# A change to a kernel

A Trainium2 kernel in raw Bass. Each change is traced through the code before it is run; then its result is given, and at the end why.

## The inputs

From the reference program:

~~~python
D_MODEL = 1024
BATCH = 1
SEQ = 256
DEPTH = 2
N_MIXERS = 2
N_POOL_LAYERS = (DEPTH + 1) // 2
N_MLA_LAYERS = DEPTH // 2
POOL_WINDOWS = (2, 4, 8, 16)
N_POOL_GROUPS = len(POOL_WINDOWS)
POOL_GROUP = D_MODEL // N_POOL_GROUPS
N_HEADS = D_MODEL // 128
QK_NOPE_DIM = 128
QK_ROPE_DIM = 64
V_HEAD_DIM = 128
Q_LORA_RANK = 3 * D_MODEL // 8
KV_LORA_RANK = D_MODEL // 8
QK_HEAD_DIM = QK_NOPE_DIM + QK_ROPE_DIM
ROPE_THETA = 10000.0
Q_BLOCK = 128
D_FF = ((8 * D_MODEL // 3 + 255) // 256) * 256
RMS_EPS = 1e-6
DEPTH_2 = 1
MEM_LEN = 256
NSA_HEADS = 8
NSA_KV_HEADS = 2
NSA_HEAD_DIM = 64
NSA_REP = NSA_HEADS // NSA_KV_HEADS
CMP_BLOCK = 32
CMP_STRIDE = 16
SEL_BLOCK = 64
N_SELECT = 16
WINDOW = 512
NSA_WIDTH = NSA_HEADS * NSA_HEAD_DIM
KV_WIDTH = NSA_KV_HEADS * NSA_HEAD_DIM
GMLP_WIDTH = 256
GMLP_GROUPS = 4
GMLP_CHUNK = 128
CONV_WIDTH = 256
CONV_TAPS = 31
MIX_WIDTH = NSA_WIDTH + GMLP_WIDTH + CONV_WIDTH
IN_WIDTH = sum(IN_SPLITS)
XATTN_HEADS = 4
D_FF_2 = 2816
def setup_inputs(seed=0):
    out = dict(first_inputs(seed))
    for name, value in second_inputs(seed + 1).items():
        if name != "x":
            out[name + "_2"] = value
    return out
def setup_inputs(seed=0):
    import zlib
    import numpy as np
    out = dict(_drawn_inputs(seed))
    spreads = {}
    factors = {'norm_mix': 2.823,
     'norm_ffn': 2.699,
     'pool_scale': 2.942,
     'mla_q_norm': 8.0,
     'mla_kv_norm': 8.0,
     'mix_norm_g_2': 3.068,
     'gmlp_ln_g_2': 8.0,
     'gmlp_ln_b_2': 8.0,
     'gmlp_bs_2': 8.0,
     'conv_dw_b_2': 3.306,
     'conv_ln_g_2': 5.937,
     'conv_ln_b_2': 7.751,
     'mix_out_g_2': 3.68,
     'xattn_norm_g_2': 8.0,
     'mem_norm_g_2': 8.0,
     'ffn_norm_g_2': 4.936,
     'ffn_dw_b_2': 5.005,
     'final_norm_g_2': 2.894}
    for name, (base, spread) in spreads.items():
        noise = np.random.default_rng([zlib.crc32(name.encode()), seed]).standard_normal(out[name].shape)
        drawn = base * np.exp(spread * noise) if base else spread * noise
        out[name] = __import__('jax').numpy.asarray(drawn.astype(out[name].dtype))
    for name, factor in factors.items():
        out[name] = (out[name] * factor).astype(out[name].dtype)
    return out
~~~

## The kernel

This version passes the check below. Parts that the changes do not touch are left out, as marked.

~~~python
from contextlib import ExitStack
import numpy as np
import concourse.bass as bass
from concourse import mybir
F32 = mybir.dt.float32
F32R = mybir.dt.float32r
I32 = mybir.dt.int32
ACT = mybir.ActivationFunctionType
ALU = mybir.AluOpType
AX = mybir.AxisListType
P = 128
SEQ = 256
NT = SEQ // P
# ... lines 14 to 47 left out
TAPS = 31
# ... lines 49 to 56 left out
POOL_TAPS = 18
VECTOR_TAPS = [(k, 0) for k in range(TAPS)] + [(k, 1) for k in range(POOL_TAPS, TAPS)]
# ... lines 59 to 64 left out
C_CDW = 78
# ... lines 66 to 107 left out
def weight_blocks(w):
# ... lines 109 to 161 left out
    cols("z_u", win, zg, GW)
# ... lines 163 to 172 left out
def build(nc, w, consts, bands, out):
    blocks = weight_blocks(w)
    names = [b[0] for b in blocks]
    at = {name: names.index(name) for name in names}
# ... lines 177 to 180 left out
    out_dram = out.rearrange("b (t p) d -> p (b t) d", p=P)
    def gate_up(layer):
        if layer < 2:
            return (w["ffn_w_gate"][layer], w["ffn_w_up"][layer])
        return (w["ffn_w_up_2"][0][:, 0:FF], w["ffn_w_up_2"][0][:, FF:2 * FF])
    def down_rows(layer):
        return w["ffn_w_down"][layer] if layer < 2 else w["ffn_w_down_2"][0]
    with ExitStack() as ctx:
        def sb(name, shape, dt=F32):
            return ctx.enter_context(nc.sbuf_tensor(name, shape, dt))
        def sem(name):
            return ctx.enter_context(nc.semaphore(name))
        raw = [sb(f"raw{s}", [P, 2048]) for s in range(3)]
        wh = [sb(f"wh{s}", [P, 2048], F32R) for s in range(3)]
        wl = [sb(f"wl{s}", [P, 2048], F32R) for s in range(3)]
        xt = sb("x_tok", [P, NT, D])
        xhl = sb("xhl", [P, 2, KD, SEQ], F32R)
        xh, xl = xhl[:, 0, :, :], xhl[:, 1, :, :]
        mh = sb("mh", [P, KD, SEQ], F32R)
        ml = sb("ml", [P, KD, SEQ], F32R)
        km = sb("k_mem", [P, KD, SEQ])
        vm = sb("v_mem", [P, NT, D])
        ksw = sb("ksw", [P, GROUPS, 2, SEQ])
        s2 = [sb(f"s2_{g}", [P, HALF]) for g in range(GROUPS)]
        identr = sb("identr", [P, P], F32R)
        maskr = sb("maskr", [P, P], F32R)
        con = sb("con", [P, NCONST])
        col = sb("col", [P, NCOLS])
        gain = sb("gain", [P, D])
        junk = sb("junk", [P, HALF])
        tapped = sb("tapped", [P, SEQ])
        ss = sb("ss", [P, 16, NT, 2])
        st1 = sb("st1", [P, 16, NT])
        st2 = sb("st2", [P, 16, NT])
        rstd = sb("rstd", [P, 16, NT])
        mhalf = sb("mhalf", [P, 16])
        cs = sb("cs", [P, NT, ROPE])
        sn = sb("sn", [P, NT, ROPE])
        base = nc.sbuf_base
        REGION = 58688
        ctx.enter_context(nc.sbuf_tensor("region", [P, REGION // 4], F32))
        base = (base + 31) // 32 * 32
        cursor = [0]
        def at_(name, shape, dt=F32, off=None):
            if off is not None:
                cursor[0] = off
            n = 4
            for d in shape[1:]:
                n *= d
            t = nc.alloc_sbuf_tensor_at(name, shape, dt, offset=base + cursor[0])
            cursor[0] += (n + 31) // 32 * 32
            assert cursor[0] <= REGION - 32, (name, cursor[0])
            return t
        memt = at_("mem_tok", [P, NT, D], off=0)
        band = at_("band", [P, NPOOL])
        bandr = at_("bandr", [P, NPOOL])
        pscale = at_("pscale", [P, D])
        prow = [at_(f"prow{i}", [P, P]) for i in range(4)]
        posi = at_("posi", [P, NT], I32)
        posf = at_("posf", [P, NT])
        ang = at_("ang", [P, NT, ROPE // 2])
        kk = at_("kk", [P, NT, ROPE // 2])
        r0 = at_("r0", [P, NT, ROPE // 2])
        r1 = at_("r1", [P, NT, ROPE // 2])
        draw = [at_(f"draw{s}", [P, D], off=(0 if s == 0 else None)) for s in range(3)]
        dh = [at_(f"dh{s}", [P, D], F32R) for s in range(3)]
        dl = [at_(f"dl{s}", [P, D], F32R) for s in range(3)]
        th = [at_(f"th{s}", [P, SEQ]) for s in range(3)]
        pr = [at_(f"pr{s}", [P, SEQ]) for s in range(3)]
        ga = at_("ga", [P, SEQ])
        cg = [at_(f"cg{s}", [P, SEQ]) for s in range(3)]
        cu = [at_(f"cu{s}", [P, SEQ]) for s in range(3)]
        gs = at_("gs", [P, SEQ])
        us = at_("us", [P, SEQ])
        hh = [at_(f"hh{s}", [P, SEQ], F32R) for s in range(3)]
        hl = [at_(f"hl{s}", [P, SEQ], F32R) for s in range(3)]
        XN = 9 * D * 4
        xn = at_("xn", [P, NT, D], off=XN)
        ds = at_("ds", [P, NT, MLA_DOWN], off=0)
        qn = at_("qn", [P, HEADS, SEQ])
        qr = at_("qr", [P, NT, HEADS * ROPE])
        qrt = at_("qrt", [P, HEADS // 2, SEQ])
        kn = at_("kn", [P, HEADS, SEQ])
        vv = at_("vv", [P, NT, HEADS * P])
        kr = at_("kr", [P, NT, 3 * ROPE])
        krt = at_("krt", [P, 2, SEQ])
        ra = at_("ra", [P, HEADS * ROPE])
        rb = at_("rb", [P, HEADS * ROPE])
        sc = [at_(f"sc{s}", [P, 3 * P]) for s in range(2)]
        pt = [at_(f"pt{s}", [P, 3 * P]) for s in range(2)]
        stat = at_("stat", [P, HEADS, 4, NT])
        mst = at_("mst", [P, 4, 2, NT])
        qt = at_("qt", [P, REP, SEQ], off=0)
        kvc = at_("kvc", [P, 2, SEQ])
        vsw = at_("vsw", [P, NT, 2 * P])
        x4 = at_("x4", [P, 2, GROUPS, SEQ])
        fl = at_("fl", [P, 2, CMP_KT, GROUPS, NCMP])
        cw1 = at_("cw1", [P, 2, CMP_KT, DH])
        cw2 = at_("cw2", [DH, 2, DH])
        hg = at_("hg", [DH, 4, 2 * GROUPS * NCMP])
        kcm = at_("kcm", [P, GROUPS, NCMP])
        hvr = at_("hvr", [DH, NSA_HEADS * NCMP])
# ... lines 283 to 288 stand in the diff
        yn = at_("yn", [P, NT, D], off=XN)
        e1 = at_("e1", [P, HALF])
        e2 = at_("e2", [P, HALF])
        e3 = at_("e3", [P, HALF])
        wst = at_("wst", [P, GG, P])
        bsc = at_("bsc", [P, GG])
        lng = at_("lng", [P, 2, 2, GW])
        p2 = [gain[:, g * HALF:(g + 1) * HALF] for g in range(GROUPS)]
        nst = at_("nst", [P, 4, NT, 2, NSA_HEADS])
        lst = at_("lst", [P, 80])
        x4_flat = x4[:, :, :, :].rearrange("p a g s -> p (a g s)")
        vg, uu = [x4_flat[:, i * HALF:(i + 1) * HALF].rearrange("p (t c) -> p t c", t=NT) for i in range(2)]
        pct = kvc[:, 0, :]
        ws = acc2[:, :]
        cm = [cw1[:, 0, :, :].rearrange("p k d -> p (k d)")[:, 240 * i:240 * i + 240] for i in range(4)]
        qx = at_("qx", [P, KD, SEQ], off=0)
        sx = [at_(f"sx{s}", [P, NT, SEQ]) for s in range(2)]
        px = [at_(f"px{s}", [P, NT, SEQ]) for s in range(2)]
        xst = at_("xst", [P, XHEADS, 4, NT])
        bank = [ctx.enter_context(nc.psum_tensor(f"bank{i}", [P, HALF], F32)) for i in range(8)]
        raw_full = [sem(f"raw_full{s}") for s in range(3)]
        hi_done, lo_done, block_used = sem("hi_done"), sem("lo_done"), sem("block_used")
        d_full = [sem(f"d_full{s}") for s in range(3)]
        d_hi, d_lo, down_done = sem("d_hi"), sem("d_lo"), sem("down_done")
        tanh_done, gated, prod_done = sem("tanh_done"), sem("gated"), sem("prod_done")
        gate_done, gate_sum, up_sum = sem("gate_done"), sem("gate_sum"), sem("up_sum")
        h_hi, h_ready = sem("h_hi"), sem("h_ready")
        conv_in, conv_tap = sem("conv_in"), sem("conv_tap")
        x_loaded, con_loaded, band_loaded = sem("x_loaded"), sem("con_loaded"), sem("band_loaded")
        mem_loaded, rows_loaded, pscale_loaded = sem("mem_loaded"), sem("rows_loaded"), sem("pscale_loaded")
        late_rows_loaded = sem("late_rows_loaded")
        gain_loaded, pos_loaded = sem("gain_loaded"), sem("pos_loaded")
        last_gain_loaded = sem("last_gain_loaded")
        tapped_done = sem("tapped_done")
        cols_t, cols_done, taps_halved = sem("cols_t"), sem("cols_done"), sem("taps_halved")
        pool_scaled = sem("pool_scaled")
        sq_done, rstd_done = sem("sq_done"), sem("rstd_done")
        res_done, xn_done = sem("res_done"), sem("xn_done")
        t_done, t_hi, t_lo = sem("t_done"), sem("t_hi"), sem("t_lo")
        bank_sum = sem("bank_sum")
        gained = sem("gained")
        mem_out = sem("mem_out")
        region_free = sem("region_free")
        scaled = sem("scaled")
        rope_a, rope_s = sem("rope_a"), sem("rope_s")
        ds_out, mla_sq, mla_rs, mla_scaled = sem("ds_out"), sem("mla_sq"), sem("mla_rs"), sem("mla_scaled")
        cq_t, cq_hi, cq_lo = sem("cq_t"), sem("cq_hi"), sem("cq_lo")
        kr_done, kr_t, kr_out = sem("kr_done"), sem("kr_t"), sem("kr_out")
        qk_mm, qk_out = sem("qk_mm"), sem("qk_out")
        v_mm, v_out = sem("v_mm"), sem("v_out")
# ... lines 339 to 343 left out
        z_ws, ws_loaded, ws_cut = sem("z_ws"), sem("ws_loaded"), sem("ws_cut")
        hc_done, cv_tap, cv_tap_pool = sem("hc_done"), sem("cv_tap"), sem("cv_tap_pool")
# ... lines 346 to 356 left out
        o_cmp, comp_in = sem("o_cmp"), sem("comp_in")
# ... lines 358 to 457 left out
        def _(act):
# ... lines 459 to 499 left out
            def after(name):
                hi(at[name] + 3)
# ... lines 502 to 705 left out
            def gelu_square(i):
                act.wait_ge(block_used, at[("z_v", "z_u")[i]] + 1)
                act.wait_ge(*((hc_done, 1) if i == 0 else (gz_d, 3)))
                act.activation(e1[:, :], bank[3][:, :], ACT.Square).then_inc(gz_a, 1)
            def gelu_tanh(i):
                act.wait_ge(gz_d, 3 * i + 2)
                act.activation(e1[:, :], e2[:, :], ACT.Tanh, scale=GELU_S).then_inc(gz_a, 1)
            nsa_exp(0, 0)
            act.wait_ge(block_used, at["z_vsw"] + 1)
            act.activation(vsw[:, :, :].rearrange("p a s -> p (a s)"), bank[7][:, :], ACT.Copy).then_inc(z_out, 1)
            after("z_vsw")
            nsa_exp(0, 1)
            act.wait_ge(block_used, at["z_gl"] + 1)
            act.activation(glf[:, :], bank[3][0:24, 0:SEQ], ACT.Tanh, scale=0.5).then_inc(gl_a, 1)
            after("z_gl")
            act.wait_ge(block_used, at["z_kcvc"] + 1)
            act.activation(kvc[:, :, :].rearrange("p a s -> p (a s)"), bank[2][:, :], ACT.Copy).then_inc(z_out, 1)
            nsa_pt(0, 0)
            nsa_exp(1, 0)
            after("z_kcvc")
            nsa_pt(0, 1)
            nsa_exp(1, 1)
            gelu_square(0)
            nsa_pt(1, 0)
            gelu_tanh(0)
            nsa_exp(2, 0)
            after("z_v")
            nsa_pt(1, 1)
            nsa_exp(2, 1)
            act.wait_ge(cmp_mm, 1)
            hs = bank[2][0:DH, 0:60]
            act.activation(hg[:, 0, :], hs, ACT.Square).then_inc(cmp_a, 1)
            act.wait_ge(cmp_d, 2)
            act.activation(hg[:, 1, :], hg[:, 2, :], ACT.Tanh, scale=GELU_S).then_inc(cmp_a, 1)
            nsa_pt(2, 0)
            nsa_exp(3, 0)
            gelu_square(1)
# ... lines 743 to 755 stand in the diff
                                   accum_out=lst[:, 32 + 2 * s + t:33 + 2 * s + t]).then_inc(y_sq, 1)
            nsa_pt(3, 0)
            nsa_exp(4, 0)
            nsa_pt(3, 1)
            nsa_exp(4, 1)
            act.wait_ge(cm_e, 1)
            act.activation(cm[1], cm[0], ACT.Exp, scale=NSA_SCALE).then_inc(cm_e, 1)
            nsa_pt(4, 0)
            nsa_exp(5, 0)
            act.wait_ge(gy_done, GG)
            y_squares(1, 512, 768)
            mem_block(6)
            nsa_pt(4, 1)
            nsa_exp(5, 1)
            act.wait_ge(pc_t, NT)
# ... lines 771 to 781 stand in the diff
                act.wait_ge(y_nsa, t + 1)
                act.activation(junk_for(y_sq, 5 + t, HALF), yn[:, t, 0:HALF], ACT.Square,
                               accum_out=lst[:, 32 + t:33 + t]).then_inc(y_sq, 1)
            split_t(6, xh, C_MOUT, 4, range(4), 4)
            after("mem7")
            for i in WOUT_ORDER[:3]:
                after(f"wout{i}")
            squares(7, xt, res_done, 17)
            split_t(7, xh, C_XN, 0)
            after(f"wout{WOUT_ORDER[3]}")
            def x_q(h):
                act.wait_ge(block_used, at[f"xq{h}"] + 1)
                act.activation(qx[:, 2 * h:2 * h + 2, :].rearrange("p a s -> p (a s)"), bank[QUERY_BANK[h]][:, :], ACT.Copy) \
                   .then_inc(q_out, 1)
                if h < 2:
                    after(f"xq{h}")
            def x_exp(h):
                act.wait_ge(a_max, h + 1)
                for t in range(NT):
                    act.activation(sx[h % 2][:, t, :], bank[4 + h % 2][:, t * SEQ:(t + 1) * SEQ], ACT.Exp, scale=XSCALE,
                                   bias=xst[:, h, 1, t:t + 1], accum_out=xst[:, h, 2, t:t + 1]) \
                       .then_inc(a_exp, 1)
            def x_pt(h):
                act.wait_ge(a_t, h + 1)
                if h >= 2:
                    act.wait_ge(ao_mm, h - 1)
                act.activation(px[h % 2][:, :, :].rearrange("p a s -> p (a s)"), bank[6][:, :], ACT.Copy) \
                   .then_inc(a_out, 1)
            def x_o(h):
                act.wait_ge(ao_mm, h + 1)
                act.activation(mh[:, 2 * h:2 * h + 2, :].rearrange("p a s -> p (a s)"), bank[7][:, :], ACT.Copy) \
                   .then_inc(ao_hi, 1)
            x_q(0)
            x_q(1)
            x_exp(0)
            for h in range(1, XHEADS + 1):
                if h >= 2:
# ... lines 819 to 832 left out
        def _(dve):
# ... lines 834 to 860 left out
            def residual(r, last, count):
                for t in range(NT):
                    for c in range(2):
# ... lines 864 to 868 left out
                        dve.tensor_tensor(part, bank[2 * t + c][:, :], part, ALU.add).then_inc(res_done, 1)
# ... lines 870 to 895 left out
            def ffn(layer, before):
                n0, m0 = at[f"ffn{layer}"], STEPS * layer
                def step(j, i, jj):
# ... lines 899 to 901 left out
                    if layer < 2:
                        gate, both = bank[4 + 2 * (jj % 2)], bank[5 + 2 * (jj % 2)]
                        dve.wait_ge(gate_done, m + 1)
                        dve.tensor_reduce(gs[:, :], gate[:, :].rearrange("p (a s) -> p s a", a=2), AX.X, ALU.add) \
# ... lines 906 to 910 left out
                        dve.tensor_reduce(us[:, :], both[:, :].rearrange("p (a s) -> p s a", a=2), AX.X, ALU.add) \
# ... lines 912 to 914 left out
                    else:
                        dve.wait_ge(conv_in, 2 * j + 2)
                        for half, (src, dst) in enumerate(((g, cg[s]), (u, cu[s]))):
                            for back in (1, 2):
# ... lines 919 to 921 left out
                                dve.scalar_tensor_tensor(
                                    out=dst[:, back:SEQ], in0=src[:, 0:SEQ - back],
                                    scalar=col[:, bass.ds(j + c, 1)], in1=dst[:, back:SEQ],
                                    op0=ALU.mult, op1=ALU.add).then_inc(conv_tap, 1)
# ... lines 926 to 928 left out
                    dve.scalar_tensor_tensor(out=ga[:, :], in0=th[s][:, :], scalar=1.0, in1=g,
                                             op0=ALU.add, op1=ALU.mult).then_inc(gated, 1)
# ... lines 931 to 974 left out
            def after(name):
                lo(at[name] + 3)
# ... lines 977 to 984 left out
            then(dve.tensor_scalar(kk[:, :, :], ang[:, :, :], float(1.0 / (2 * np.pi)), magic, ALU.mult, ALU.add))
            then(dve.tensor_scalar(kk[:, :, :], kk[:, :, :], -magic, None, ALU.add))
            rest = 2 * np.pi
            src = ang
            for bits in (2 ** 5, 2 ** 14, 2 ** 23, None):
                part = float(np.float32(rest)) if bits is None else float(np.floor(rest * bits) / bits)
                rest -= part
                then(dve.scalar_tensor_tensor(out=r0[:, :, :], in0=kk[:, :, :], scalar=-part, in1=src[:, :, :],
                                              op0=ALU.mult, op1=ALU.add))
# ... lines 994 to 998 left out
            dve.tensor_scalar(r1[:, :, :], r1[:, :, :], float(np.pi / 2), None, ALU.add).then_inc(rope_a, 1)
# ... lines 1000 to 1041 left out
            def rope(src, dst, nh, t):
# ... lines 1043 to 1052 left out
                return dve.tensor_tensor(dst, ra[:, 0:n], rb[:, 0:n], ALU.add)
# ... lines 1054 to 1081 left out
            def mla_max(h):
# ... lines 1083 to 1085 left out
                for t, (a, b) in enumerate(((0, P), (P, 3 * P))):
                    ins = dve.tensor_tensor_reduce(sc[h % 2][:, a:b], bank[4 + h % 2][:, a:b], mask[:, a:b], MLA_SCALE,
                                                   3.0 * NEG, ALU.add, ALU.max, stat[:, h, 0, t:t + 1])
# ... lines 1089 to 1098 left out
                dve.wait_ge(o_hi, h + 1)
                dve.tensor_tensor(xl[:, h, :], bank[7][:, (h % 2) * SEQ:(h % 2 + 1) * SEQ], xh[:, h, :].bitcast(F32),
                                  ALU.subtract).then_inc(o_lo, 1)
            for h in range(2):
                mla_max(h)
                mla_norm(h)
            for h in range(HEADS):
                if h + 2 < HEADS:
                    mla_max(h + 2)
                mla_o(h)
                if h + 2 < HEADS:
                    mla_norm(h + 2)
                if h in (2, 4, 6):
                    after(("uq2", "ukv", "wo0")[h // 2 - 1])
            after("wo1")
            after("wo2")
            residual(2, block_used, at["wo3"] + 1)
            dve.sem_inc(region_free, 1)
            norm(4, 4, C_FFN + 8)
            after("wo3")
            ffn(1, "mem3")
            residual(3, down_done, 3 + 2 * STEPS)
            dve.wait_ge(gain_loaded, 16)
            times_gain()
            dve.memset(kcm[:, :, :], 0.0).then_inc(kcm_zero, 1)
            dve.memset(hc[:, :, 0:PAD], 0.0)
            normalise(6)
            after("mem4")
            split_t(5, xh, xl, C_MIXN, 0)
            after("mem5")
            times_rstd()
            after("z_a")
            dve.wait_ge(z_out, 1)
            then(dve.scalar_tensor_tensor(out=hc[:, :, PAD:PAD + SEQ], in0=e1[:, :].rearrange("p (a s) -> p a s", a=2),
                                          scalar=1.0, in1=bank[4][:, :].rearrange("p (a s) -> p a s", a=2),
                                          op0=ALU.add, op1=ALU.mult))
            dve.sem_inc(hc_done, 1)
# ... lines 1136 to 1152 stand in the diff
                for g in range(GROUPS):
                    a = g * REP + j0
                    ins = dve.tensor_reduce(nst[:, 0, t, br, a:a + n], bank[g][:, :].rearrange("p (j s) -> p j s", j=n),
                                            AX.X, ALU.max)
                then(ins)
                top, bias = [nst[:, i, t, br, :].rearrange("p (g j) -> p g j", g=GROUPS)[:, :, j0:j0 + n] for i in (0, 1)]
                dve.tensor_scalar(bias, top, -NSA_SCALE, None, ALU.mult).then_inc(n_max, 1)
            def gelu_in(i):
                dve.wait_ge(gz_a, 2 * i + 1)
                dve.tensor_scalar(e3[:, :], e1[:, :], GELU_C, 1.0, ALU.mult, ALU.add).then_inc(gz_d, 1)
                dve.wait_ge(gz_d, 3 * i + 1)
                dve.tensor_tensor(e2[:, :], e3[:, :], bank[3][:, :], ALU.mult).then_inc(gz_d, 1)
            def gelu_out(i):
                dve.wait_ge(gz_a, 2 * i + 2)
                dve.scalar_tensor_tensor(out=(vg, uu)[i], in0=e1[:, :].rearrange("p (t c) -> p t c", t=NT), scalar=1.0,
                                         in1=bank[3][:, :].rearrange("p (t c) -> p t c", t=NT), op0=ALU.add,
                                         op1=ALU.mult).then_inc(gz_d, 1)
                dve.wait_ge(gz_d, 3 * i + 3)
            gv = gate[:, :, :].rearrange("p t (h b) -> p t b h", b=3)
            def acc_evict(t, br):
                dve.wait_ge(o_all, (2, 4, 8, 12)[2 * t + br])
                r = nst[:, 3, t, br, :]
                then(dve.reciprocal(r, nst[:, 2, t, br, :]))
                then(dve.tensor_tensor(r, r, gv[:, t, 1 + br, :], ALU.mult))
                r = r.rearrange("p (h d) -> p h d", d=1).to_broadcast([P, NSA_HEADS, DH])
                dst = (yn[:, t, 0:HALF], acc2[:, :])[br]
                dve.tensor_tensor(dst.rearrange("p (h d) -> p h d", d=DH),
                                  bank[4 + br][:, :].rearrange("p (h d) -> p h d", d=DH), r, ALU.mult) \
                   .then_inc(acc_out, 1)
                if br == 1:
                    dve.wait_ge(acc_out, 2 * t + 2)
                    return dve.tensor_tensor(yn[:, t, 0:HALF], yn[:, t, 0:HALF], acc2[:, :], ALU.add)
            def comp_add(t):
                dve.wait_ge(o_cmp, t + 1)
                return dve.tensor_tensor(yn[:, t, 0:HALF], bank[2 + t][:, :], yn[:, t, 0:HALF], ALU.add)
            conv(0, 2)
            after("z_gt")
            conv(2, 8)
            after("z_q0")
            conv(8, 12)
            after("z_q1")
            conv(12, 18)
            after("z_ksw")
            nsa_max(0)
            conv(18, 24)
            after("z_vsw")
            conv(24, 26)
            after("z_gl")
            dve.wait_ge(gl_t, 1)
            dve.tensor_scalar(gate[:, :, :], bank[3][:, SEQ:SEQ + NT * 24].rearrange("p (t c) -> p t c", t=NT), 1.0, 0.5,
# ... lines 1203 to 1209 stand in the diff
                              [list(x4[:, a, :, :].ap[0]), [2, CMP_KT], [SEQ, GROUPS], [CMP_STRIDE, NCMP]])
                pe_ = col[:, C_PE + a * CMP_KT:C_PE + (a + 1) * CMP_KT]
                pe_ = bass.AP(pe_.tensor, pe_.offset, [list(pe_.ap[0]), [1, CMP_KT], [0, GROUPS], [0, NCMP]])
# ... lines 1213 to 1219 stand in the diff
            for t in range(NT):
                dve.bn_stats(lst[:, 6 * t:6 * t + 6], vg[:, t, :])
            then(dve.memset(lst[:, 60:61], 0.0))
            for t in range(NT):
# ... lines 1224 to 1230 stand in the diff
            dve.wait_ge(cmp_d, 1)
            dve.tensor_tensor(hg[:, 2, :], hg[:, 3, :], hs, ALU.mult).then_inc(cmp_d, 1)
            dve.wait_ge(cmp_a, 2)
            half = GROUPS * NCMP
            dve.scalar_tensor_tensor(out=hg[:, 3, 0:half], in0=hg[:, 1, 0:half], scalar=1.0, in1=hs[:, 0:half],
                                     op0=ALU.add, op1=ALU.mult).then_inc(cmp_d, 1)
            def per_head(ap):
                return ap.rearrange("p (a n) -> p a n", a=1).to_broadcast([DH, REP, NCMP])
            for g in range(GROUPS):
                c = half + g * NCMP
                dve.scalar_tensor_tensor(out=hvr[:, g * REP * NCMP:(g + 1) * REP * NCMP]
                                         .rearrange("p (a n) -> p a n", a=REP), in0=per_head(hg[:, 1, c:c + NCMP]),
                                         scalar=1.0, in1=per_head(hs[:, c:c + NCMP]), op0=ALU.add, op1=ALU.mult)                    .then_inc(cmp_d, 1)
            nsa_max(3)
            dve.wait_ge(ln_rs, 1)
            dve.wait_ge(z_params, 64)
            for t in range(NT):
                then(dve.tensor_scalar(vg[:, t, :], vg[:, t, :], lst[:, 12 + 2 * t:13 + 2 * t], lst[:, 20 + t:21 + t],
                                       ALU.subtract, ALU.mult))
            then(dve.tensor_tensor(vg, vg, lng[:, 0, 0:1, :].to_broadcast([P, NT, GW]), ALU.mult))
            dve.tensor_tensor(vg, vg, lng[:, 0, 1:2, :].to_broadcast([P, NT, GW]), ALU.add).then_inc(vn_done, 1)
# ... lines 1252 to 1259 stand in the diff
                              bank[2][0:120, SEQ:SEQ + DH].rearrange("p (h d) -> p h d", h=1)
# ... lines 1261 to 1266 stand in the diff
            for g in range(GG):
                c = g * GW // GG
                dve.scalar_tensor_tensor(out=yn[:, :, 512 + c:512 + c + GW // GG],
# ... lines 1270 to 1275 stand in the diff
                return ap.rearrange("p (t h n) -> p t h n", t=NT, h=NSA_HEADS)
            def m2(ap):
                return ap.rearrange("p (a n) -> p a n", n=NCMP)
            def over_heads(c0):
                return con[:, c0:c0 + NT * NCMP].rearrange("p (t a n) -> p t a n", t=NT, a=1) \
                    .to_broadcast([P, NT, NSA_HEADS, NCMP])
            def per_row(ap):
                return ap.rearrange("p (a b) -> p a b", b=1).to_broadcast([P, NT * NSA_HEADS, NCMP])
            mx = lst[:, 64:80]
            for g in range(GROUPS):
                bias = con[:, K_CB:K_CB + NT * NCMP].rearrange("p (t a n) -> p t a n", t=NT, a=1) \
                    .to_broadcast([P, NT, REP, NCMP])
                sc_g = bank[2][:, 0:n240].rearrange("p (t h g n) -> p t h g n", t=NT, h=REP, g=GROUPS)[:, :, :, g, :]
                then(dve.tensor_tensor(m3(cm[2])[:, :, g * REP:(g + 1) * REP, :], sc_g, bias, ALU.add))
            then(dve.tensor_reduce(mx, m2(cm[2]), AX.X, ALU.max))
            dve.tensor_tensor(m2(cm[0]), m2(cm[2]), per_row(mx), ALU.subtract).then_inc(cm_e, 1)
            nsa_max(5)
            dve.wait_ge(cm_e, 2)
            then(dve.tensor_tensor(m3(cm[2]), m3(cm[1]), over_heads(K_C01), ALU.mult))
            then(dve.tensor_reduce(mx, m2(cm[2]), AX.X, ALU.add))
            then(dve.tensor_scalar(mx, mx, TINY, None, ALU.max))
            then(dve.reciprocal(mx, mx))
            then(dve.tensor_tensor(mx.rearrange("p (t h) -> p t h", t=NT), mx.rearrange("p (t h) -> p t h", t=NT),
                                   gv[:, :, 0, :], ALU.mult))
            dve.tensor_tensor(m2(cm[3]), m2(cm[2]), per_row(mx), ALU.mult).then_inc(pc_done, 1)
            dve.wait_ge(ycs_t, 1)
            for t in range(NT):
                dve.bn_stats(lst[:, 6 * t:6 * t + 6], bank[3][:, t * CW_:(t + 1) * CW_])
            then(dve.memset(lst[:, 60:61], 0.0))
            for t in range(NT):
                dve.bn_aggr(lst[:, 40 + 2 * t:42 + 2 * t], lst[:, 6 * t:6 * t + 6]).then_inc(vn_done, 1)
            acc_evict(1, 0)
            dve.wait_ge(ln_rs, 2)
            e3v = e3[:, :].rearrange("p (t c) -> p t c", t=NT)
            e2v = e2[:, :].rearrange("p (t c) -> p t c", t=NT)
            for t in range(NT):
                then(dve.tensor_scalar(e3[:, t * GW:(t + 1) * GW], bank[3][:, t * GW:(t + 1) * GW],
                                       lst[:, 40 + 2 * t:41 + 2 * t], lst[:, 44 + t:45 + t], ALU.subtract,
                                       ALU.mult))
            then(dve.tensor_tensor(e3v, e3v, lng[:, 1, 0:1, :].to_broadcast([P, NT, GW]), ALU.mult))
            dve.tensor_tensor(e2v, e3v, lng[:, 1, 1:2, :].to_broadcast([P, NT, GW]), ALU.add) \
               .then_inc(cvln_done, 1)
# ... lines 1318 to 1336 stand in the diff
                   .then_inc(y_scaled, 1)
            split_t(6, xh, xl, C_MOUT, 4, range(4), 4)
            after("mem7")
            for i in WOUT_ORDER[:2]:
                after(f"wout{i}")
            residual(4, block_used, at[f"wout{WOUT_ORDER[3]}"] + 1)
            normalise(7)
            split_t(7, xh, xl, C_XN, 0)
            for i in WOUT_ORDER[2:]:
                after(f"wout{i}")
            def x_max(h):
                dve.wait_ge(a_mm, h + 1)
                then(dve.tensor_reduce(xst[:, h, 0, :], bank[4 + h % 2][:, :].rearrange("p (t s) -> p t s", t=NT), AX.X,
                                       ALU.max))
                dve.tensor_scalar(xst[:, h, 1, :], xst[:, h, 0, :], -XSCALE, None, ALU.mult).then_inc(a_max, 1)
            def x_norm(h):
                dve.wait_ge(a_exp, 2 * h + 2)
                then(dve.reciprocal(xst[:, h, 3, :], xst[:, h, 2, :]))
                for t in range(NT):
                    dve.tensor_scalar(sx[h % 2][:, t, :], sx[h % 2][:, t, :], xst[:, h, 3, t:t + 1], None, ALU.mult) \
                       .then_inc(a_norm, 1)
            def x_o(h):
                dve.wait_ge(ao_hi, h + 1)
                dve.tensor_tensor(ml[:, 2 * h:2 * h + 2, :].rearrange("p a s -> p (a s)"), bank[7][:, :],
                                  mh[:, 2 * h:2 * h + 2, :].rearrange("p a s -> p (a s)").bitcast(F32),
                                  ALU.subtract).then_inc(ao_lo, 1)
            after("xq0")
            after("xq1")
            x_max(0)
            x_norm(0)
            for h in range(1, XHEADS + 1):
                if h >= 2:
                    after(("xq2", "xq3", "xo0")[h - 2])
                if h < XHEADS:
                    x_max(h)
                    x_norm(h)
                x_o(h - 1)
# ... lines 1374 to 1383 left out
        def _(pool):
# ... lines 1385 to 1389 left out
            def inverse_rms(q):
                for t in range(NT):
                    one = slice(t, t + 1)
                    pool.wait_ge(sq_done, 4 * q + 2 * t + 2)
                    then(pool.tensor_scalar(st1[:, q, one], ss[:, q, t, 0:1], ss[:, q, t, 1:2], EPS, ALU.add, ALU.add))
                    pool.tensor_tensor(rstd[:, q, one], st1[:, q, one], mhalf[:, 0:1], ALU.pow).then_inc(rstd_done, 1)
            def inverse_rms_after_norm():
                for t in range(NT):
# ... lines 1398 to 1400 left out
                    then(pool.tensor_scalar(st1[:, 6, one], ss[:, 6, t, 0:1], ss[:, 6, t, 1:2], r, ALU.add, ALU.mult))
                    then(pool.tensor_scalar(st1[:, 6, one], st1[:, 6, one], r, EPS, ALU.mult, ALU.add))
# ... lines 1403 to 1419 left out
            for part, width in ((0, QLR), (1, KVR)):
                pool.wait_ge(mla_sq, 2 * part + 2)
                then(pool.tensor_scalar(mst[:, 1, part, :], mst[:, 0, part, :], 1.0 / width, EPS, ALU.mult, ALU.add))
# ... lines 1423 to 1438 left out
            def conv(k0, k1):
                for k in range(k0, k1):
                    tap = col[:, C_CDW + 2 * k + 1:C_CDW + 2 * k + 2]
                    if k == 0:
                        ins = pool.tensor_scalar(yc[:, 1, :], hc[:, 1, 0:SEQ], tap, col[:, C_CDB + 1:C_CDB + 2],
                                                 ALU.mult, ALU.add)
                    else:
                        pool.wait_ge(cv_tap_pool, k)
                        pool.tensor_scalar(tapped[:, :], hc[:, 1, k:k + SEQ], tap, None, ALU.mult) \
                            .then_inc(tapped_done, 1)
                        pool.wait_ge(tapped_done, k)
                        ins = pool.tensor_tensor(yc[:, 1, :], yc[:, 1, :], tapped[:, :], ALU.add)
                    ins.then_inc(cv_tap_pool, 1)
            def layer_norm_rstd(i, src, dst):
                pool.wait_ge(vn_done, 2 if i == 0 else 5)
                var = lst[:, src:src + 4].rearrange("p (t b) -> p t b", b=2)[:, :, 1]
                then(pool.tensor_scalar(lst[:, 16 + 2 * i:18 + 2 * i], var, 1.0, 4.0 * EPS if i == 0 else EPS,
                                        ALU.mult, ALU.add))
# ... lines 1457 to 1459 left out
            conv(0, POOL_TAPS)
# ... lines 1461 to 1463 left out
            then(pool.tensor_scalar(lst[:, 56:60], lst[:, 34:38], 1.0 / 256, 4.0 * EPS, ALU.mult, ALU.add))
            pool.tensor_tensor(lst[:, 50:54], lst[:, 56:60], mhalf[:, 0:4], ALU.pow).then_inc(y_rs, 1)
            for t in range(NT):
                pool.wait_ge(y_sq, 5 + t)
                then(pool.tensor_scalar(lst[:, 54 + t:55 + t], lst[:, 32 + t:33 + t], 1.0 / 512, EPS, ALU.mult, ALU.add))
# ... lines 1469 to 1478 left out
        def _(pe):
# ... lines 1480 to 1912 left out
            nsa_pv(1, 0)
            pe.wait_ge(gz_d, 3)
            tokens_half("z_u", 3, 0, xh, xl)
            nsa_pv(1, 1)
            nsa_scores(3)
            nsa_turn(2, 0)
            tokens_half("z_u", 3, 1, xh, xl)
            nsa_turn(2, 1)
            nsa_pv(2, 0)
            tokens_half("mem6", 7, 0, mh, ml)
            pe.wait_ge(cmp_d, 5)
            for g in range(GROUPS):
                pe.matmul(bank[2][g * DH:(g + 1) * DH, 64:64 + NCMP], cw2[:, 0, :], hg[:, 3, g * NCMP:(g + 1) * NCMP],
                          start=True, stop=True)
            ins = pe.matmul(bank[2][0:120, SEQ:SEQ + DH], hvr[:, :], cw2[:, 1, :], start=True, stop=True)
            ins.then_inc(cmp_mm, 1)
            nsa_pv(2, 1)
            nsa_scores(4)
            nsa_turn(3, 0)
            pe.wait_ge(vn_done, 3)
            pe.wait_ge(gz_d, 6)
            for g in range(GG):
                c = g * GW // GG
                ins = pe.matmul(bank[3][:, :].rearrange("p (t c) -> p t c", t=NT)[:, :, c:c + GW // GG], wst[:, g, :],
                                vg[:, :, c:c + GW // GG], start=True, stop=True, skip_group_check=True)
            ins.then_inc(mix_mm, 1)
            nsa_turn(3, 1)
            nsa_pv(3, 0)
            pe.wait_ge(cmp_out, 1)
            pe.wait_ge(vbd_set, 1)
            for t, j in ((t, j) for t in range(NT) for j in range(REP)):
                c = (t * REP + j) * GROUPS * NCMP
                ins = pe.matmul(bank[2][:, c:c + GROUPS * NCMP], qt[:, j, t * P:(t + 1) * P],
                                kcm[:, :, :].rearrange("p g n -> p (g n)"), start=True, stop=True)
            ins.then_inc(sc_mm, 1)
            nsa_pv(3, 1)
# ... lines 1949 to 1955 stand in the diff
                                       yc[:, c, t * P:(t + 1) * P], ident)
            ins.then_inc(ycs_t, 1)
            tokens_half("mem6", 7, 1, mh, ml)
            nsa_turn(4, 1)
            nsa_pv(4, 0)
            pe.wait_ge(pc_done, 1)
            for t in range(NT):
                pe.transpose(bank[2][0:120, t * P:(t + 1) * P], cm[3][:, t * 120:(t + 1) * 120], ident).then_inc(pc_t, 1)
            pe.wait_ge(mem_out, 7)
            tokens_half("mem7", 7, 0, mh, ml)
            nsa_pv(4, 1)
            def nsa_comp(t):
                pe.matmul(bank[2 + t][:, :], pct[0:120, t * P:(t + 1) * P], vbd[0:120, :], start=True, stop=True) \
                  .then_inc(o_cmp, 1)
            nsa_turn(5, 0)
            pe.wait_ge(pc_out, 1)
            nsa_comp(0)
            nsa_turn(5, 1)
            nsa_pv(5, 0)
            pe.wait_ge(cvln_done, 1)
            nsa_comp(1)
            nsa_pv(5, 1)
            pe.wait_ge(comp_in, NT)
            pe.wait_ge(y_scaled, 4)
            turn(yn, 0, range(4, KD))
            tokens_half("mem7", 7, 1, mh, ml)
            pe.wait_ge(t_lo, KD * 6 + 4)
            row_block("wout2", 2, xh, xl, True, False, (1,), False)
            row_block("wout3", 3, xh, xl, False, False, (1,), False)
            pe.wait_ge(y_scaled, 6)
            turn(yn, 4, range(4))
            row_block("wout2", 2, xh, xl, True, False, (0,))
            row_block("wout3", 3, xh, xl, False, False, (0,))
            pe.wait_ge(t_lo, KD * 7)
            row_block("wout0", 0, xh, xl, False, False)
            row_block("wout1", 1, xh, xl, False, True)
# ... lines 1992 to 2074 left out
~~~

## The check

Each version is built for the chip and then run in the instruction-level simulator with its race detector on. The run must end, and the outputs must be finite and agree with the reference within bounds. A version can fail by a data race, a semaphore race, a deadlock, NaN or inf, wrong values, a read of memory that it has not written, or a refusal by the build. The simulator fills memory that was never written with NaN and refuses most reads of bytes that still belong to an earlier tile. The race detector takes semaphore waits and drains, with what follows from them, as order. Queue order serves between TensorE's matmuls and transposes, except in the row-tile case below; on another engine it does not order a compute instruction's write after an earlier compute instruction's read, whatever the distance. It also counts as data races, when nothing orders them, two engines on one PSUM bank and 32-partition quadrant, reads included; two matmuls from different row tiles of one tiling mode into one bank and quadrant; and two Pool instructions in which different Q7 cores both read or both write the same 16 partitions, the cores being counted from each operand's start partition. A wait on an engine's compute instruction covers its earlier compute instructions. Most reads of SBUF or PSUM bytes last written under another tensor's name are refused, padding included.

## Change 1, to the kernel above

~~~diff
--- before.py
+++ after.py
@@ -283,6 +283,7 @@
         vbd = at_("vbd", [P, NSA_HEADS * DH])
         hc = at_("hc", [P, 2, PAD + SEQ])
         yc = at_("yc", [P, 2, SEQ])
+        yd = at_("yd", [P, SEQ])
         gate = at_("gate", [P, NT, 24])
         glf = at_("glf", [24, SEQ])
         acc2 = at_("acc2", [P, HALF])
@@ -743,13 +744,13 @@
             nsa_pt(2, 1)
             gelu_tanh(1)
             nsa_exp(3, 1)
-            after("z_u")
             act.wait_ge(cmp_mm, 2)
             act.wait_ge(kcm_zero, 1)
             for g in range(GROUPS):
                 rows_ = slice(g * DH, (g + 1) * DH)
                 ins = act.activation(kcm[rows_, g, :], bank[2][rows_, 64:64 + NCMP], ACT.Copy, scale=0.5)
             ins.then_inc(cmp_out, 1)
+            after("z_u")
             def y_squares(s, a, b):
                 for t in range(NT):
                     act.activation(junk_for(y_sq, 2 * s + t - 1, b - a), yn[:, t, a:b], ACT.Square,
@@ -771,11 +772,11 @@
             act.activation(pct[0:120, :], bank[2][0:120, 0:SEQ], ACT.Copy).then_inc(pc_out, 1)
             act.wait_ge(cvln_done, 1)
             act.activation(e1[:, :], e2[:, :], ACT.Tanh, scale=0.5).then_inc(cv_a, 1)
-            after("mem6")
             nsa_pt(5, 0)
             act.wait_ge(cy_done, 1)
             y_squares(2, 768, 1024)
             nsa_pt(5, 1)
+            after("mem6")
             split_t(6, xh, C_MOUT, 0, range(4, KD))
             mem_block(7)
             for t in range(NT):
@@ -1136,17 +1137,21 @@
             def conv(first, last):
                 for k, c in VECTOR_TAPS[first:last]:
                     tap = col[:, C_CDW + 2 * k + c:C_CDW + 2 * k + c + 1]
-                    if k == 0:
+                    if (k, c) == (POOL_TAPS, 1):
+                        ins = dve.tensor_scalar(yd[:, :], hc[:, 1, k:k + SEQ], tap, None, ALU.mult)
+                    elif k == 0:
                         ins = dve.tensor_scalar(yc[:, 0, :], hc[:, 0, 0:SEQ], tap, col[:, C_CDB:C_CDB + 1],
                                                 ALU.mult, ALU.add)
                     else:
-                        if (k - 1, c) in VECTOR_TAPS:
-                            dve.wait_ge(cv_tap, VECTOR_TAPS.index((k - 1, c)) + 1)
-                        else:
-                            dve.wait_ge(cv_tap_pool, k)
-                        ins = dve.scalar_tensor_tensor(out=yc[:, c, :], in0=hc[:, c, k:k + SEQ], scalar=tap,
-                                                       in1=yc[:, c, :], op0=ALU.mult, op1=ALU.add)
+                        dve.wait_ge(cv_tap, VECTOR_TAPS.index((k - 1, c)) + 1)
+                        acc = (yc[:, 0, :], yd[:, :])[c]
+                        ins = dve.scalar_tensor_tensor(out=acc, in0=hc[:, c, k:k + SEQ], scalar=tap,
+                                                       in1=acc, op0=ALU.mult, op1=ALU.add)
                     ins.then_inc(cv_tap, 1)
+            def conv_join():
+                dve.wait_ge(cv_tap, len(VECTOR_TAPS))
+                dve.wait_ge(cv_tap_pool, POOL_TAPS)
+                dve.tensor_tensor(yc[:, 1, :], yc[:, 1, :], yd[:, :], ALU.add).then_inc(cv_tap, 1)
             def nsa_max(b):
                 t, br, j0, n = BATCHES[b]
                 dve.wait_ge(n_mm, b + 1)
@@ -1203,7 +1208,7 @@
                               ALU.add, ALU.mult).then_inc(gl_done, 1)
             dve.wait_ge(gl_done, 1)
             nsa_max(1)
-            conv(26, 30)
+            conv(26, 33)
             dve.wait_ge(shifted, 64)
             for a in range(2):
                 src = bass.AP(x4[:, a, :, :].tensor, x4[:, a, :, :].offset,
@@ -1213,7 +1218,7 @@
                 dve.tensor_tensor(fl[:, a, :, :, :], src, pe_, ALU.add).then_inc(fl_done, 1)
             dve.wait_ge(fl_done, 2)
             after("z_kcvc")
-            conv(30, 31)
+            conv(33, 34)
             gelu_in(0)
             nsa_max(2)
             gelu_out(0)
@@ -1224,7 +1229,7 @@
                 dve.bn_aggr(lst[:, 12 + 2 * t:14 + 2 * t], lst[:, 6 * t:6 * t + 6]).then_inc(vn_done, 1)
             acc_evict(0, 0)
             after("z_v")
-            conv(31, 36)
+            conv(34, 39)
             dve.wait_ge(cmp_a, 1)
             hs = bank[2][0:DH, 0:60]
             dve.tensor_scalar(hg[:, 3, :], hg[:, 0, :], GELU_C, 1.0, ALU.mult, ALU.add).then_inc(cmp_d, 1)
@@ -1252,8 +1257,6 @@
             then(acc_evict(0, 1))
             gelu_in(1)
             gelu_out(1)
-            after("z_u")
-            conv(36, len(VECTOR_TAPS))
             dve.wait_ge(cmp_mm, 2)
             dve.wait_ge(cmp_out, 1)
             dve.tensor_tensor(vbd[0:120, :].rearrange("p (h d) -> p h d", d=DH),
@@ -1261,6 +1264,8 @@
                               .to_broadcast([120, NSA_HEADS, DH]),
                               con[0:120, K_BLK:K_BLK + NSA_HEADS].rearrange("p (h d) -> p h d", d=1)
                               .to_broadcast([120, NSA_HEADS, DH]), ALU.mult).then_inc(vbd_set, 1)
+            conv(39, len(VECTOR_TAPS))
+            conv_join()
             nsa_max(4)
             dve.wait_ge(mix_mm, 1)
             dve.wait_ge(z_ws, 48)
@@ -1270,6 +1275,7 @@
                                          in0=bank[3][:, :].rearrange("p (t c) -> p t c", t=NT)[:, :, c:c + GW // GG],
                                          scalar=bsc[:, g:g + 1], in1=uu[:, :, c:c + GW // GG], op0=ALU.add,
                                          op1=ALU.mult).then_inc(gy_done, 1)
+            after("z_u")
             n240 = NT * NSA_HEADS * NCMP
             dve.wait_ge(sc_mm, 1)
             def m3(ap):
@@ -1318,19 +1324,18 @@
             dve.wait_ge(cv_a, 1)
             dve.scalar_tensor_tensor(out=yn[:, :, 768:1024], in0=e1[:, :].rearrange("p (t c) -> p t c", t=NT),
                                      scalar=1.0, in1=e2v, op0=ALU.add, op1=ALU.mult).then_inc(cy_done, 1)
-            after("mem6")
-            for t in range(NT):
-                ins = comp_add(t)
-                ins.then_inc(comp_in, 1)
+            comp_add(0).then_inc(comp_in, 1)
             dve.sem_inc(y_nsa, 1)
             dve.wait_ge(y_rs, 1)
             for t in range(NT):
                 for i, a, b in ((1, 512, 768), (2, 768, 1024)):
                     dve.tensor_scalar(yn[:, t, a:b], yn[:, t, a:b], lst[:, 48 + 2 * i + t:49 + 2 * i + t], None,
                                       ALU.mult).then_inc(y_scaled, 1)
+            comp_add(1).then_inc(comp_in, 1)
             dve.wait_ge(comp_in, NT)
             acc_evict(1, 1).then_inc(y_nsa, 1)
             split_t(6, xh, xl, C_MOUT, 0, range(4, KD))
+            after("mem6")
             for t in range(NT):
                 dve.wait_ge(y_rs, 2 + t)
                 dve.tensor_scalar(yn[:, t, 0:HALF], yn[:, t, 0:HALF], lst[:, 48 + t:49 + t], None, ALU.mult) \
@@ -1949,7 +1954,7 @@
             nsa_scores(5)
             nsa_turn(4, 0)
             pe.wait_ge(gy_done, GG)
-            pe.wait_ge(cv_tap, len(VECTOR_TAPS))
+            pe.wait_ge(cv_tap, len(VECTOR_TAPS) + 1)
             for t in range(NT):
                 for c in range(2):
                     ins = pe.transpose(bank[3][:, t * CW_ + c * P:t * CW_ + (c + 1) * P],
~~~

### Trace

1. The hunks, in order.
- Allocation: new `yd = at_("yd", [P, SEQ])`, 1024 bytes per partition, between `yc` and `gate`; `gate`, `glf` and `acc2` move up.
- ACT: `after("z_u")` moves behind the `kcm` copies and `cmp_out`.
- ACT: `after("mem6")` moves behind `nsa_pt(5, 1)`.
- DVE `conv`: channel half 1 accumulates in `yd` from tap 18; new `conv_join` adds `yd` to `yc[:, 1, :]` and increments `cv_tap`.
- DVE: ranges become `conv(26, 33)`, `conv(33, 34)`, `conv(34, 39)`, `conv(39, len)` plus the join, the last one after `vbd_set`.
- DVE: `after("z_u")` moves behind the `gy_done` loop.
- DVE tail: `comp_add(0)` and `comp_add(1)` are split around the `y_scaled` loop; `after("mem6")` moves behind `split_t(6)`.
- PE: the `cv_tap` wait rises by one.

2. Tap counts. `VECTOR_TAPS` has 31 entries with c = 0 and 13 with c = 1 (k = 18..30), 44 in all. Index 31 is (18, 1). `conv(26, 33)` runs (26..30, 0), then (18, 1) as the fresh `tensor_scalar` into `yd`, then (19, 1), which waits `cv_tap` >= index((18,1)) + 1 = 32. A middle trip, index 34 = (21, 1), waits 34. The last, index 43 = (30, 1), waits 43. The slices 0-2, 2-8, 8-12, 12-18, 18-24, 24-26, 26-33, 33-34, 34-39, 39-44 leave no gap. Is `yd` read before it is written? No: its first operation reads only `hc` and `tap`.

3. Join. It waits `cv_tap` >= 44 and `cv_tap_pool` >= 18. Pool runs k = 0..17, one increment each, 18 in all. Its last `yc[:, 1, :]` write is therefore complete. PE waits 45, and 44 + 1 = 45, so the transposes of `yc` see the joined sum. Addition and `tensor_scalar` with a `[P, 1]` scalar, all fp32 in SBUF, are legal on the Vector engine. The convolution logic closes.

4. Where do the bytes of `yd` go? The placed tensors starting at `qt` (off=0), each rounded to 32:
- `qt` 4·256·4 = 4096, end 4096.
- `kvc` 2048, end 6144.
- `vsw` 2048, end 8192.
- `x4` 2·2·256·4 = 4096, end 12288.
- `fl` 2·16·2·15·4 = 3840, end 16128. CMP_KT = 32·64/128 = 16; NCMP = (256-32)/16 + 1 = 15, which agrees with 240 = 2·8·15 in `cm`.
- `cw1` 2·16·64·4 = 8192, end 24320.
- `cw2` 512, end 24832.
- `hg` 4·60·4 = 960, end 25792.
- `kcm` 120, rounded to 128, end 25920.
- `hvr` 120·4 = 480, end 26400.
- `vbd` 2048, end 28448.
- `hc` 2·(30+256)·4 = 2288, rounded to 2304, end 30752 (31 causal taps give PAD = 30).
- `yc` 2048, end 32800.
- `yd` 1024, end 33824.
- `gate` 192, end 34016.
- `glf` 1024, end 35040.
- `acc2` 2048, end 37088.
The next line is `yn = at_("yn", [P, NT, D], off=XN)` with XN = 9·1024·4 = 36864. Without `yd`, `acc2` ended at 36064, 800 bytes below `yn`. With it, `acc2` occupies 35040 to 37088 and covers the first 224 bytes of `yn`.

5. Does the allocator stop this? The only assertion is `cursor[0] <= REGION - 32`, or 58656. 37088 passes, and `off=XN` resets the cursor downwards silently. These addresses are handed out deliberately as overlays, as `xn` and `yn` show. The build therefore does not object on the printed lines. The overlap is `acc2[:, 456:512]` with `yn[:, 0, 0:56]`.

6. Are both live at once? `acc_evict(0, 0)` writes `yn[:, 0, 0:HALF]` with `acc_out` at 1. Later `acc_evict(0, 1)` writes all of `acc2[:, :]` with `acc_out` at 2, which overwrites bytes 36864 to 37087 under the name `acc2`. It then waits `acc_out` >= 2 and issues `dve.tensor_tensor(yn[:, t, 0:HALF], yn[:, t, 0:HALF], acc2[:, :], ALU.add)`. With t = 0, in0 includes `yn[:, 0, 0:56]`, whose bytes were last written as `acc2`. That is a read of bytes last written under another tensor's name. Even if it were let through, 56 columns of one branch's output for tile 0 would be replaced by a copy of the other branch's columns.
Is this a race instead? The `acc_out` wait orders the two evictions before the addition. Between the two evictions the same queue has waits on later Vector work, such as the one on `cmp_d`, and a wait covers an engine's earlier instructions. So this pair is ordered, and the failure is ownership.

7. Could `ws = acc2[:, :]` fail earlier? Its end also overlaps `xn[:, 0, 0:56]` and `yn`. The load of `ws`, its reader and their waits are in lines left out, so an earlier race or refused read there is possible but not shown. `acc_evict(0, 0)` writing `yn` against the reader of `ws` is likewise unseen.

8. Removed positions of the waits. `comp_add(0)` still waits `o_cmp` >= 1, and `comp_add(1)` waits 2. PE's `nsa_comp(1)` stands right behind the wait for `cvln_done`, issued before them, and no cycle shows. Is the early `sem_inc(y_nsa, 1)` safe for ACT's read of `yn[:, 0, 0:HALF]`? ACT first passes `mem_block(7)`, and the second half of `mem7` on PE sits behind `pe.wait_ge(comp_in, NT)`, so both additions are complete if `mem_block` waits on that block, whose body is left out.

9. The weight blocks. `after("mem6")` on DVE now follows `split_t(6, ..., range(4, KD))`. PE reaches `turn(yn, 0, ...)` and the second half of `mem7` on `y_scaled` >= 4 and `comp_in`, neither behind that call. `row_block("wout2")` follows the split. The order of the block list and the bodies of `hi` and `lo` are left out; no cycle appears in the printed lines. The moved `after("z_u")` calls come before later work that already waits on PE signals and show no cycle either.

10. Weighing. The convolution split is sound, and the scheduling moves show no deadlock. The displaced `acc2` overlaps live `yn` by 224 bytes on every schedule, and the first shown consequence is the refused read of `yn[:, 0, 0:56]` in `acc_evict(0, 1)`. A race through the unseen `ws` accesses ranks second, wrong values third. The forecast is a read of bytes that hold another tensor's data.

Verdict before the run: it reads memory that it has not written, or goes out of bounds (chance of passing: 3 in 100).

### Result

The version failed with a data race.

~~~text
RaceCondition: Single-core race (core 0)
WRITE(acc2_126) without proper synchronization with prior op READ(xn_93) which is PE instruction #2843, but this WRITE is only synchronized with PE instructions through #2794. The current op is SDMA packets on SWDGE queue 0 (qPoolDynamic) engines 0,1,2,3,4,5,6,7,8,9,10,11,12,13,14,15 (#7 on engine 0).
Prior Instruction I-6530 :  PE Matmult wait:S[xn_done]>=17 out=[dt.float32@bank0_set:[[512, 128], [1, 128]]] in=[dt.float32@con_set:[[612, 128], [1, 128]], dt.float32@xn_93_set:[[2048, 128], [1, 128]]] start_tensor_calc=True stop_tensor_calc=True is_transpose=True tile_size=(128, 128) tile_position=(0, 0) 
Current Instruction I-3703 :  PL DMACopy out=[dt.float32@acc2_126_set:[[512, 128], [128, 4], [1, 128]]] in=[dt.float32@in_gmlp_ws_2_set:[[128, 128], [16384, 4], [1, 128]]] queue=qPoolDynamic mode=Copy oob_is_err=True cce_op=AluOpType.bypass single_packet=False ant_dge_precooked=False  update:S[ws_loaded]+=16
~~~

## Trying a fix

Steps 4 and 7 found it: the `ws` load into `acc2_126` is unordered after PE transpose #2843 reading `xn_93`, whose first 224 bytes `acc2` now covers. `yd` needs space without displacing `acc2`; `glf`'s 1024 bytes are dead after `gl_t`, before tap (18, 1), while the tail has only 448.

~~~diff
--- before.py
+++ after.py
@@ -284,7 +284,7 @@
         hc = at_("hc", [P, 2, PAD + SEQ])
         yc = at_("yc", [P, 2, SEQ])
+        gate = at_("gate", [P, NT, 24])
         yd = at_("yd", [P, SEQ])
-        gate = at_("gate", [P, NT, 24])
-        glf = at_("glf", [24, SEQ])
+        glf = yd[0:24, :]
         acc2 = at_("acc2", [P, HALF])
         yn = at_("yn", [P, NT, D], off=XN)
~~~

`yd` takes 32992 to 34016, exactly the old place of `glf`, so `acc2` ends at 36064 again, below 36864. The Vector engine passes `gl_t` before its first `yd` write, so the PE reads of `glf` are over, and that write fills all 256 columns before any read. The risk is a left-out use of `glf` that a slice does not serve, or a hidden fault in the moved `after` calls. Chance of passing: 85 in 100.

The patched version passed the check.

The run confirms that `yd` in the old place of `glf` returns `acc2` below `yn` and passes the check; the patched version was not run on a chip. This cures the fault and adds no wait; it gives up nothing of the convolution split. That the PE reads of `glf` end before `gl_t`, and that every use of `glf` accepts a slice, rested on left-out lines. The moved `after` calls were not tested alone.

## Why change 1 failed

The rule comes from the check's text and the message: two accesses to the same SBUF bytes by different engines, at least one of them a write, need an order by semaphore waits or drains, or by what follows from them. The message shows that a DMA's write counts as such an access. Before the change the layout protected these lines: `acc2` ended at 36064, 800 bytes below `xn`, so the load of `ws` needed no order after the reads of `xn`.

A chip would be exposed too (not run). The Trainium skill's architecture page calls unsynchronised concurrent access to one memory a real hazard, and the overlap is physical. If the weights land first, the transpose reads them as activations.

The trace in hindsight. Steps 4 and 5 found the overlap and their sums hold. Steps 6 and 10 ranked its effects wrongly. Step 6 went to `acc_evict(0, 1)`, a late reader, and step 10 put the race through `ws = acc2[:, :]` second. Step 7 had rightly named that race as "possible but not shown"; that the order is missing came from the message, not from step 7.

The printed code argued for the earlier use. PE reads `wst` for the `mix_mm` matmuls, and `ws`, going by the semaphores `ws_loaded` and `ws_cut`, is likely its staging buffer; the message shows the load from `gmlp_ws_2` into `acc2` that increments `ws_loaded`. It is then likely filled and consumed before `acc_evict(0, 1)` overwrites `acc2`, though the lines that consume it are left out. Its load was written for a layout in which `acc2` shared no byte with `xn`, so it meets the new neighbour first.

Step 6 also understates the damage: the addition writes `yn[:, 0, 0:56]`, which are also the last 56 columns of its `acc2` input. The refused read forecast there was not reached. The patched version does not have it, because the two tensors no longer overlap.

To carry over. When a buffer is inserted before others in a hand-placed overlay, add up the ends up to the next fixed `off=`. For any new overlap, pair each access of the moved buffer under every alias, DMA loads included, with the accesses of the tensors that it now covers. Where at least one of the two writes they need an order, and most reads of bytes last written under the other name are refused. Start with the earliest user of the moved buffer.
